# A change to a kernel

A Trainium2 kernel in Tile. Each change is traced through the code before it is run; then its result is given, and at the end why.

## The inputs

From the reference program:

~~~python
D_MODEL = 2048
BATCH = 1
SEQ = 256
DEPTH = 2
CHUNK = 64
EPS = 1e-6
N_EVEN = (DEPTH + 1) // 2
N_ODD = DEPTH // 2
GM_BLOCK = 128
GM_GROUPS = 8
GM_WIDTH = D_MODEL
GM_GROUP_DIM = GM_WIDTH // GM_GROUPS
SSM_D_INNER = D_MODEL
SSM_HEAD_DIM = 64
SSM_HEADS = SSM_D_INNER // SSM_HEAD_DIM
SSM_GROUPS = 4
SSM_HEADS_PER_GROUP = SSM_HEADS // SSM_GROUPS
SSM_STATE = 128
SSM_CONV = 4
SSM_CHUNK = CHUNK
SSM_CONV_DIM = SSM_D_INNER + 2 * SSM_GROUPS * SSM_STATE
EVEN_IN = 2 * GM_WIDTH + SSM_D_INNER + SSM_CONV_DIM + SSM_HEADS
EVEN_MIX = GM_WIDTH + SSM_D_INNER
MLA_HEADS = 16
MLA_Q_RANK = 512
MLA_KV_RANK = 512
MLA_NOPE = 128
MLA_ROPE = 64
MLA_V = 128
MLA_QK = MLA_NOPE + MLA_ROPE
ODD_IN = MLA_Q_RANK + MLA_KV_RANK + MLA_ROPE
ATTN_BLOCK = 128
ROPE_THETA = 10000.0
MAX_OFFSET_CHUNKS = 64
D_FF = 5632
FFN_CONV = 3
kernel_name = "hybrid_gmlp_ssd_mla_convffn"
~~~

The reference program's inputs, by name, type and shape:

~~~text
x: float32 [1, 256, 2048]
positions: int32 [1, 256]
norm_mix: float32 [2, 2048]
norm_ffn: float32 [2, 2048]
norm_final: float32 [2048]
ev_w_in: float32 [1, 2048, 9248]
ev_gm_ln_g: float32 [1, 8, 256]
ev_gm_ln_b: float32 [1, 8, 256]
ev_gm_ws: float32 [1, 8, 128, 128]
ev_gm_bs: float32 [1, 8, 128]
ev_conv_w: float32 [1, 4, 3072]
ev_conv_b: float32 [1, 3072]
ev_dt_bias: float32 [1, 32]
ev_a_log: float32 [1, 32]
ev_d_skip: float32 [1, 32]
ev_ssm_norm_w: float32 [1, 2048]
ev_w_out: float32 [1, 4096, 2048]
od_w_in: float32 [1, 2048, 1088]
od_q_norm: float32 [1, 512]
od_kv_norm: float32 [1, 512]
od_w_uq: float32 [1, 512, 3072]
od_w_ukv: float32 [1, 512, 4096]
od_w_o: float32 [1, 2048, 2048]
ff_w_up: float32 [2, 2048, 11264]
ff_conv_w: float32 [2, 3, 5632]
ff_conv_b: float32 [2, 5632]
ff_w_down: float32 [2, 5632, 2048]
~~~

## The kernel

This version passes the check below.

~~~python
import math
from contextlib import ExitStack
import numpy as np
import concourse.bass as bass
import concourse.tile as tile
from concourse import mybir
from concourse._compat import with_exitstack
F32 = mybir.dt.float32
F32R = mybir.dt.float32r
I32 = mybir.dt.int32
AF = mybir.ActivationFunctionType
ALU = mybir.AluOpType
AX = mybir.AxisListType
P = 128
D = 2048
S = 256
KD = D // P
FF = 5632
KF = FF // P
EPS = 1e-6
ZW = 416
SCALE = 192 ** -0.5
NEG = -1e30
MAGIC = 12582912.0
WARM = 6
TWO_PI = 2.0 * math.pi
C1 = 6.28125
C2 = float(np.float32(np.float32((TWO_PI - C1) * 2 ** 18).astype(np.int64) / 2 ** 18))
C3 = float(np.float32(TWO_PI - C1 - C2))
def stat_stream(w, cols=None, front=0):
    if cols is not None:
        w = w[:, cols]
    k, n = w.shape
    t = w.reshape(k // P, P, n // P, P).transpose(2, 0, 1, 3)
    if front:
        a = t[:front]
        t = np.concatenate([a[:, :-2].reshape(-1, P, P), a[:, -2:].reshape(-1, P, P), t[front:].reshape(-1, P, P)])
    t = t.reshape(-1, 8, P, P)
    return np.ascontiguousarray(t.transpose(0, 2, 1, 3)).reshape(-1, P, 1024)
def mov_stream(w, cw):
    k, n = w.shape
    t = w.reshape(k // 256, 2, P, n // cw, cw).transpose(3, 0, 2, 1, 4)
    return np.ascontiguousarray(t).reshape(-1, P, 2 * cw)
def feat(v):
    return np.ascontiguousarray(v.reshape(-1, P).T)
VEC = {}
def pack_vectors(parts):
    off, cols = 0, []
    for name, a in parts:
        VEC[name] = off
        cols.append(feat(a))
        off += cols[-1].shape[1]
    return np.ascontiguousarray(np.concatenate(cols, 1))
def shape_constants():
    i = np.arange(P)
    ident = np.eye(P)
    tri = (i[:, None] <= i[None, :]).astype(float)
    negm = np.where(i[:, None] <= i[None, :], 0.0, NEG)
    ones = np.ones((P, P))
    m0 = np.where(i[None, :] // 64 <= i[:, None] // 64, 0.0, NEG)
    m1 = np.concatenate([np.zeros((P, P)), m0], 1)
    sign = np.where(i % 64 < 32, 1.0, -1.0)[:, None]
    sel = np.zeros((P, 32))
    for h in range(32):
        sel[h, h] = sel[h + 32, h] = 1.0
    inv = (np.float32(10000.0) ** (-(np.arange(0, 64, 2, dtype=np.float32)) / np.float32(64)))
    invf = np.tile(inv.astype(np.float32), 4)[:, None]
    parts = [("ident", ident), ("tri", tri), ("negm", negm), ("ones", ones), ("mask", np.concatenate([m0, m1], 1)),
             ("sign", sign), ("sel", sel), ("invf", invf)]
    off, offs = 0, {}
    for n, a in parts:
        offs[n] = (off, off + a.shape[1])
        off += a.shape[1]
    return np.concatenate([a for _, a in parts], 1).astype(np.float32), offs
CONST, COFF = shape_constants()
@with_exitstack
def trunk(ctx: ExitStack, tc: tile.TileContext, a, out):
    nc = tc.nc
    V, G, A = nc.vector, nc.gpsimd, nc.scalar
    cp = ctx.enter_context(tc.tile_pool(name="cp", bufs=1))
    wp = ctx.enter_context(tc.tile_pool(name="wp", bufs=3))
    sp = ctx.enter_context(tc.tile_pool(name="sp", bufs=61))
    tp = ctx.enter_context(tc.tile_pool(name="tp", bufs=10))
    mp = ctx.enter_context(tc.tile_pool(name="mp", bufs=4))
    pa = ctx.enter_context(tc.tile_pool(name="pa", bufs=4, space=bass.MemoryType.PSUM))
    pm = ctx.enter_context(tc.tile_pool(name="pm", bufs=4, space=bass.MemoryType.PSUM))
    cnt = [0]
    def nm(s):
        cnt[0] += 1
        return f"{s}_{cnt[0]}"
    def slot(dt=F32):
        return sp.tile([P, 512], dt, tag="s2k", name=nm("s"))
    def tmp(dt=F32):
        return tp.tile([P, S], dt, tag="t1k", name=nm("t"))
    def tiny(shape, tag, bufs=4):
        return mp.tile(shape, F32, tag=tag, name=nm(tag), bufs=bufs)
    pin = tc.keep_in_program_order
    def behind_of(i, first):
        tc.add_manual_dep(i.ins, first.ins.name,
                          mybir.DependencyInfo(mybir.DependencyClass.NoSync, mybir.DependencyReason.DATA),
                          reason="order")
    keep = lambda i: i
    def mm(*args, **kw):
        return nc.tensor.matmul(*args, **kw)
    def tr(*args):
        return nc.tensor.transpose(*args)
    def acc():
        return pa.tile([P, 512], F32, tag="acc", name=nm("acc"))
    def pmis():
        return pm.tile([P, 512], F32, tag="ms", name=nm("ms"))
    seq = []
    def add(name, first=0):
        ap = a[name]
        for u in range(first, ap.shape[0]):
            seq.append((ap, u, ap.shape[2]))
    for u in range(8):
        seq.append((a["z0"], u, a["z0"].shape[2]))
        if u % 4 == 2:
            seq += [(a["bc"], 2 * n + u // 4, 1024) for n in range(2)]
    add("x")
    for n in (4, 2, 5, 3, 6, 7):
        seq += [(a["bc"], 2 * n + i, 1024) for i in range(2)]
    for c in range(4):
        for u in range(8):
            seq.append((a["v"], c * 8 + u, 1024))
        for u in range(8):
            seq.append((a["u"], c * 8 + u, 1024))
    for n in ("z1", "wout", "up0", "down0", "win1", "uv", "qk", "wo", "up1", "down1"):
        add(n)
    AHEAD, LOADS = 2, 3
    ready = []
    raws = []
    xt = []
    st = {"load": 0, "conv": 0, "cur": -1, "pos": 8}
    def load():
        i = st["load"]
        if i >= len(seq):
            return
        st["load"] += 1
        ap, u, wd = seq[i]
        raw = wp.tile([P, 1024], F32, tag="raw", name=nm("raw"), bufs=4)[:, :wd]
        if i == 0:
            for t in range(2):
                nc.sync.dma_start(out=h2[0][:, t * S:(t + 1) * S], in_=a["x0"][0][:, t * S:(t + 1) * S])
                nc.sync.dma_start(out=raw[:, t * ZW:(t + 1) * ZW], in_=ap[u][:, t * ZW:(t + 1) * ZW])
        else:
            nc.sync.dma_start(out=raw, in_=ap[u])
        raws.append(raw)
        if ap is a["z0"] and u:
            nc.sync.dma_start(out=h2[u], in_=a["x0"][u])
        if 11 <= i < 15:
            for q in range(2 * i - 22, 2 * i - 20):
                xt.append(slot())
                pin(nc.sync.dma_start(out=xt[-1], in_=a["xt"][:, q * 512:(q + 1) * 512]))
        if i == 15:
            pin(nc.sync.dma_start(out=con, in_=a["con"]))
        if i == 16:
            pin(nc.sync.dma_start(out=row, in_=a["row"].partition_broadcast(P)))
            pin(nc.sync.dma_start(out=vec[:, KD:], in_=a["vec"][:, KD:]))
    def convert():
        i = st["conv"]
        if i >= len(seq):
            return
        st["conv"] += 1
        raw, wd = raws[i], seq[i][2]
        raws[i] = None
        hi = wp.tile([P, 1024], F32R, tag="hi", name=nm("hi"))
        lo = wp.tile([P, 1024], F32R, tag="lo", name=nm("lo"))
        n = 2 if i < 2 else 1
        for c in range(n):
            q = slice(c * wd // n, (c + 1) * wd // n)
            (pin if 14 <= i < 18 else keep)(A.copy(out=hi[:, q], in_=raw[:, q]))
            V.tensor_tensor(lo[:, q], raw[:, q], hi[:, q].bitcast(F32), op=ALU.subtract)
        ready.append((hi, lo))
    def next_unit():
        st["cur"] += 1
        while st["load"] <= st["cur"] + LOADS and st["load"] < len(seq):
            load()
        while st["conv"] <= st["cur"] + min(AHEAD, st["cur"]) and st["conv"] < len(seq):
            convert()
        u = ready[st["cur"]]
        ready[st["cur"]] = None
        return u
    cur = [None]
    def next_tile():
        if st["pos"] == 8:
            cur[0] = next_unit()
            st["pos"] = 0
        p = st["pos"]
        st["pos"] += 1
        return cur[0][0][:, p * P:(p + 1) * P], cur[0][1][:, p * P:(p + 1) * P]
    bg = []
    def tick():
        while bg:
            try:
                next(bg[0])
                return
            except StopIteration:
                bg.pop(0)
    def flush():
        while bg:
            tick()
    def wstat(kt, xs):
        ps = acc()
        part(ps, kt, xs, 0, kt)
        return ps
    def part(ps, kt, xs, k0, k1):
        for k in range(k0, k1):
            hi, lo = next_tile()
            mm(ps, hi, xs[k], start=(k == 0), stop=False)
            mm(ps[:, :S], lo, xs[k][:, :S], start=False, stop=(k == kt - 1))
            if k % 2 == 1:
                tick()
    def astat(kt, xs, cw, stagger=False):
        pst = [acc(), acc()]
        group = []
        for k in range(0, kt, 2):
            hi, lo = next_unit()
            group += [(k + i, t, hi[:, i * cw:(i + 1) * cw], lo[:, i * cw:(i + 1) * cw]) for i in range(2) for t in range(2)]
            if stagger and kt - 6 <= k < kt - 2:
                continue
            if stagger and k == kt - 2:
                group.sort(key=lambda q: q[1])
            for q, t, wh, wl in group:
                xh = xs[q][:, t * P:(t + 1) * P]
                xl = xs[q][:, S + t * P:S + (t + 1) * P]
                mm(pst[t][:, :cw], xh, wh, start=(q == 0), stop=False)
                mm(pst[t][:, :cw], xh, wl, start=False, stop=False)
                mm(pst[t][:, :cw], xl, wh, start=False, stop=(q == kt - 1))
                tick()
            group = []
        return pst
    def comb(ps, hold=keep, b=None):
        b = tmp() if b is None else b
        hold(A.copy(out=b, in_=ps[:, S:]))
        V.tensor_tensor(b, ps[:, :S], b, op=ALU.add)
        return b
    def split(src, scale=None, dst=None):
        x = slot(F32R) if dst is None else dst
        if scale is None:
            A.copy(out=x[:, :S], in_=src)
            V.tensor_tensor(x[:, S:], src, x[:, :S].bitcast(F32), op=ALU.subtract)
        else:
            A.activation(x[:, :S], src, AF.Identity, bias=0.0, scale=scale)
            V.scalar_tensor_tensor(x[:, S:], src, scale, x[:, :S].bitcast(F32), op0=ALU.mult, op1=ALU.subtract)
        return x
    def newton(y, v, t):
        V.tensor_scalar(y.bitcast(I32), v.bitcast(I32), -0.5, 1597463007.0, op0=ALU.mult, op1=ALU.add)
        for _ in range(3):
            V.tensor_tensor(t, y, y, op=ALU.mult)
            V.scalar_tensor_tensor(t, t, -0.5, v, op0=ALU.mult, op1=ALU.mult)
            V.scalar_tensor_tensor(y, t, 1.5, y, op0=ALU.add, op1=ALU.mult)
    def rsqrt(v, shape, tag):
        y = tiny(shape, tag + "y")
        t = tiny(shape, tag + "t")
        newton(y, v, t)
        return y
    warm = cp.tile([P, 512], mybir.dt.bfloat16, name="warm")
    V.memset(warm, 0.0)
    con = cp.tile([P, CONST.shape[1]], F32, name="con")
    vec = cp.tile([P, a["vec"].shape[1]], F32, name="vec")
    nc.scalar.dma_start(out=vec[:, :KD], in_=a["vec"][:, :KD])
    A.activation(warm[:, :8], warm[:, :8], AF.Exp, bias=0.0, scale=1.0)
    wps = pmis()
    for i in range(WARM):
        mm(wps, warm[:, 128:256], warm, start=True, stop=True)
    h2 = [cp.tile([P, 512], F32, name=f"h{m}") for m in range(KD // 2)]
    h = [h2[m // 2][:, (m % 2) * S:(m % 2 + 1) * S] for m in range(KD)]
    def C(name):
        o = COFF[name]
        return con[:, o[0]:o[1]]
    def vc(name, i):
        o = VEC[name] + i
        return vec[:, o:o + 1]
    ident, ones = C("ident"), C("ones")
    def factor(ss, n):
        rt = token_factor(ss, n)
        return (rt,) + on_all(rt)
    def token_factor(ss, n):
        v = tiny([P, 2], "rv")
        V.tensor_scalar(v, ss, 1.0 / n, EPS, op0=ALU.mult, op1=ALU.add)
        return rsqrt(v, [P, 2], "rn")
    def on_all(rt):
        ps2 = pmis()
        for t in range(2):
            mm(ps2[:, t * P:(t + 1) * P], rt[:, t:t + 1].to_broadcast([P, P]), ident, start=True, stop=True)
        R = mp.tile([P, S], F32, tag="R", name=nm("R"), bufs=2)
        A.copy(out=R, in_=ps2[:, :S])
        return R, ps2[:, :S]
    class Sq:
        def __init__(self):
            self.parts = []
            self.acc = None
        def add(self, src, last=False):
            eng = V if last else G
            q = tmp()
            eng.tensor_tensor(q, src, src, op=ALU.mult)
            if last:
                eng.tensor_tensor(self.acc, self.acc, q, op=ALU.add)
            elif self.acc is None:
                self.acc = mp.tile([P, S], F32, tag="sqacc", name=nm("sqacc"), bufs=1)
                self.parts.append(self.acc)
                eng.tensor_copy(out=self.acc, in_=q)
            else:
                eng.tensor_tensor(self.acc, self.acc, q, op=ALU.add)
        def by_steps(self, n, box, key, wait):
            ps = pmis()
            for t in range(2):
                for i, p in enumerate(self.parts):
                    mm(ps[:, t:t + 1], p[:, t * P:(t + 1) * P], ones[:, :1], start=(i == 0), stop=(i == len(self.parts) - 1))
            rt = token_factor(ps[:, :2], n)
            for _ in range(wait):
                yield
            box[key] = on_all(rt)[0]
            yield
        def spread(self, n):
            ps = pmis()
            for i, p in enumerate(self.parts):
                mm(ps[:, :S], ones, p, start=(i == 0), stop=(i == len(self.parts) - 1))
            R = mp.tile([P, S], F32, tag="R", name=nm("R"), bufs=2)
            v = tmp()
            V.tensor_scalar(v, ps[:, :S], 1.0 / n, EPS, op0=ALU.mult, op1=ALU.add)
            newton(R, v, tmp())
            return R
    def pending(sq, n=D, wait=6, small=False):
        box = {}
        def gen():
            for _ in range(wait):
                yield
            if small:
                yield from sq.by_steps(n, box, "v", 8)
                return
            box["v"] = sq.spread(n)
            yield
        bg.append(gen())
        return box
    class Lazy(list):
        def __init__(self, f):
            self.f, self.got = f, {}
        def __getitem__(self, i):
            if i not in self.got:
                self.got[i] = self.f(i)
            return self.got[i]
    xs = Lazy(lambda m: split(h[m], vc("nm0", m)))
    row = cp.tile([P, 96], F32, name="row")
    selr = cp.tile([P, 32], F32R, name="selr")
    wsT = [slot(), slot()]
    bs = [slot(), slot()]
    rw = [slot(), slot()]
    def small_loads():
        for i in range(2):
            pin(nc.gpsimd.dma_start(out=wsT[i], in_=a["wsT"][:, i * 512:(i + 1) * 512]))
            G.memset(wsT[i].rearrange("p (g i) -> p g i", g=4)[64:, :, :64], 0.0)
            pin(nc.gpsimd.dma_start(out=bs[i], in_=a["bs"][:, i * 512:(i + 1) * 512].partition_broadcast(P)))
            yield
    def rowsums():
        for i in range(2):
            ps = pmis()
            mm(ps, ones, wsT[i], start=True, stop=True)
            A.copy(out=rw[i], in_=ps)
            yield
    cosT = cp.tile([P, S], F32, name="cosT")
    sinT = cp.tile([P, S], F32, name="sinT")
    def rope_tables():
        yield
        pi = tmp(I32)
        nc.sync.dma_start(out=pi, in_=a["pos"].partition_broadcast(P))
        ang = tmp()
        pin(V.tensor_copy(out=ang, in_=pi))
        V.tensor_scalar(ang, ang, C("invf"), None, op0=ALU.mult)
        kk = tmp()
        V.tensor_scalar(kk, ang, 1.0 / TWO_PI, None, op0=ALU.mult)
        V.tensor_scalar(kk, kk, MAGIC, MAGIC, op0=ALU.add, op1=ALU.subtract)
        for c in (C1, C2, C3):
            V.scalar_tensor_tensor(ang, kk, -c, ang, op0=ALU.mult, op1=ALU.add)
        V.tensor_scalar(ang, ang, 3.1415925, -3.1415925, op0=ALU.min, op1=ALU.max)
        yield
        ab = tmp()
        A.activation(ab, ang, AF.Abs, bias=0.0, scale=1.0)
        V.tensor_scalar(ab, ab, -1.0, math.pi / 2, op0=ALU.mult, op1=ALU.add)
        A.activation(sinT, ang, AF.Sin, bias=0.0, scale=C("sign"))
        A.activation(cosT, ab, AF.Sin, bias=0.0, scale=1.0)
        yield
    dtt = cp.tile([P, 2, 32], F32, name="dtt")
    cum = cp.tile([P, 2, 32], F32, name="cum")
    w0 = cp.tile([P, 32], F32, name="w0")
    e1 = cp.tile([P, 32], F32, name="e1")
    cst = cp.tile([P, S], F32R, name="cst")
    def gate_z(pst, c, hold=keep):
        o = []
        for t in range(2):
            gz = slot()
            hold(A.activation(gz[:, :ZW], pst[t][:, :ZW], AF.Silu, bias=0.0, scale=rt[:, t:t + 1]))
            o.append(gz)
        return o
    BEHIND = 4
    pst, psb = [acc(), acc()], [acc(), acc()]
    ss = tiny([P, 2, 4], "xss", 1)
    bu = [None, None]
    def b_step(n, k):
        hi, lo = bu[n]
        o = (k % 8) * P
        mm(psb[n], hi[:, o:o + P], xs[k], start=(k == 0), stop=False)
        mm(psb[n][:, :S], lo[:, o:o + P], xs[k][:, :S], start=False, stop=(k == KD - 1))
    for k in range(KD):
        if k % 2 == 0:
            hi, lo = next_unit()
        o = (k % 2) * ZW
        for t in range(2):
            xh = xs[k][:, t * P:(t + 1) * P]
            xl = xs[k][:, S + t * P:S + (t + 1) * P]
            mm(pst[t][:, :ZW], xh, hi[:, o:o + ZW], start=(k == 0), stop=False)
            mm(pst[t][:, :ZW], xh, lo[:, o:o + ZW], start=False, stop=False)
            mm(pst[t][:, :ZW], xl, hi[:, o:o + ZW], start=False, stop=(k == KD - 1))
        if k >= BEHIND:
            if (k - BEHIND) % 8 == 0:
                bu = [next_unit(), next_unit()]
            for n in range(2):
                b_step(n, k - BEHIND)
    Bm, Cm = [], []
    for g in range(4):
        Bm.append(slot())
    for n in range(2):
        for k in range(KD - BEHIND, KD):
            b_step(n, k)
        comb(psb[n], pin, Bm[n][:, :S])
    def square(i):
        pin(A.activation(xt[i], xt[i], AF.Square, bias=0.0, scale=1.0, accum_out=ss[:, i // 4, i % 4:i % 4 + 1]))
    def squares():
        for i in range(8):
            square(i)
            yield
            yield
    bg.append(squares())
    waiting = [(j, comb(wstat(KD, xs))) for j in range(3)]
    flush()
    sums = tiny([P, 2], "xsum", 1)
    V.tensor_reduce(out=sums, in_=ss, op=ALU.add, axis=AX.X)
    rt, R, _ = factor(sums, D)
    bg.append(small_loads())
    xdt = tiny([P, 2, 32], "xdt", 1)
    for t in range(2):
        V.scalar_tensor_tensor(xdt[:, t, :], pst[t][:, :32], rt[:, t:t + 1], row[:, 0:32], op0=ALU.mult, op1=ALU.add)
    e = tiny([P, 2, 32], "de", 1)
    ea = tiny([P, 32], "ea", 1)
    A.activation(e, xdt, AF.Abs, bias=0.0, scale=1.0)
    A.activation(e, e, AF.Exp, bias=0.0, scale=-1.0)
    pin(A.activation(ea, row[:, 32:64], AF.Exp, bias=0.0, scale=1.0))
    gz0 = gate_z(pst, 0, pin)
    dad = tiny([P, 2, 2, 32], "dad", 1)
    def dt_prep():
        s3 = [P, 2, 32]
        z = tiny(s3, "dz", 1)
        V.tensor_scalar(z, e, 2.0, None, op0=ALU.add)
        V.reciprocal(z, z)
        yield
        V.tensor_tensor(z, z, e, op=ALU.mult)
        z2 = tiny(s3, "dz2", 1)
        V.tensor_tensor(z2, z, z, op=ALU.mult)
        q = tiny(s3, "dq", 1)
        V.tensor_scalar(q, z2, 1.0 / 17.0, None, op0=ALU.mult)
        for n in (15, 13, 11, 9, 7, 5, 3):
            V.scalar_tensor_tensor(q, q, 1.0 / n, z2, op0=ALU.add, op1=ALU.mult)
            if n % 4 == 3:
                yield
        V.scalar_tensor_tensor(q, q, 1.0, z, op0=ALU.add, op1=ALU.mult)
        V.tensor_scalar(z2, xdt, 0.0, None, op0=ALU.max)
        V.scalar_tensor_tensor(dtt, q, 2.0, z2, op0=ALU.mult, op1=ALU.add)
        yield
        for t in range(2):
            for r in range(2):
                V.scalar_tensor_tensor(dad[:, t, r, :], dtt[:, t, :], -1.0, ea, op0=ALU.mult, op1=ALU.mult)
        pin(V.tensor_copy(out=selr, in_=C("sel")))
        pin(V.tensor_scalar(cst[64:], con[64:, :S], 0.0, None, op0=ALU.mult))
        yield
    def dt_sums():
        ps = pmis()
        for t in range(2):
            mm(ps[:, t * 32:(t + 1) * 32], C("tri"), dad[:, t, 0, :], start=True, stop=True)
        mm(ps[:, 64:96], ones, dad[:, 0, 0, :], start=True, stop=True)
        V.tensor_copy(out=cum.rearrange("p a b -> p (a b)"), in_=ps[:, :64])
        A.activation(e1, cum[:, 1, :], AF.Exp, bias=0.0, scale=1.0)
        V.tensor_tensor(w0, ps[:, 64:96], cum[:, 0, :], op=ALU.subtract)
        A.activation(w0, w0, AF.Exp, bias=0.0, scale=1.0)
        V.tensor_tensor(w0, w0, dtt[:, 0, :], op=ALU.mult)
        yield
        ps = pmis()
        for t in range(2):
            mm(ps[:64, t * P:(t + 1) * P], dad[:, t].rearrange("p a b -> p (a b)"), C("tri"), start=True, stop=True)
        A.copy(out=cst[:64], in_=ps[:64, :S])
        V.tensor_tensor(cst[32:64, :], ps[32:64, :S], cst[32:64, :].bitcast(F32), op=ALU.subtract)
        yield
    bg.append(dt_prep())
    def conv_tile(b, wname, n, width, taps, bias):
        o = tmp()
        A.activation(o, b, AF.Identity, bias=bias, scale=taps[width - 1])
        for i in range(1, width):
            V.scalar_tensor_tensor(o[:, i:], b[:, :S - i], taps[width - 1 - i], o[:, i:], op0=ALU.mult, op1=ALU.add)
        return o
    def post(j, b, dst):
        G.tensor_tensor(b, b, R, op=ALU.mult)
        o = conv_tile(b, "cw", j, 4, [vc(f"cw{i}", j) for i in range(4)], vc("cb", j))
        A.activation(dst, o, AF.Silu, bias=0.0, scale=1.0)
    cbs = []
    def cb_gen(g):
        for _ in range(12):
            yield
        ps = pmis()
        B_, C_ = Bm[g][:, :S], Bm[g][:, S:]
        mm(ps[:, :S], B_[:, :P], C_, start=True, stop=True)
        mm(ps[:, S:S + P], B_[:, P:], C_[:, P:], start=True, stop=True)
        t = slot()
        A.copy(out=t[:, :384], in_=ps[:, :384])
        cbs.append(t)
        yield
    xtm = [[None] * 4, [None] * 4]
    def x_transpose(g, tiles):
        for _ in range(10):
            yield
        for t in range(2):
            ps = pmis()
            for i in range(4):
                tr(ps[:, i * P:(i + 1) * P], tiles[i][:, t * P:(t + 1) * P], ident)
            yield
            d = slot()
            (A.copy if t else V.tensor_copy)(out=d, in_=ps)
            xtm[t][g] = d
            yield
    def behind():
        j, b = waiting.pop(0)
        n = j - 16
        if n < 0:
            d = tmp()
            post(j, b, d)
            tiles.append(d)
            if j % 4 == 3:
                bg.append(x_transpose(j // 4, tiles[-4:]))
                if j == 7:
                    bg.append(dt_sums())
                if j == 11:
                    bg.append(rowsums())
        elif n < 4:
            post(j, b, Bm[n][:, :S])
        else:
            post(j, b, Bm[n - 4][:, S:])
            bg.append(cb_gen(n - 4))
    tiles = []
    for j in list(range(3, 16)) + [20, 18, 21, 19, 22, 23]:
        behind()
        waiting.append((j, comb(wstat(KD, xs))))
        if j in (7, 11):
            n = (j - 7) // 4
            post(16 + n, Bm[n][:, :S], Bm[n][:, :S])
    while waiting:
        behind()
    ys = [[None] * 4, [None] * 4]
    def bc3(ap):
        return ap.unsqueeze(2).to_broadcast([P, 8, 64])
    def v3(ap):
        return ap.rearrange("p (h d) -> p h d", h=8)
    def ssd(g):
        cb = cbs[g]
        h0 = 8 * g
        Ms = []
        xdd = slot()
        G.tensor_tensor(v3(xdd), v3(xtm[0][g]), bc3(w0[:, h0:h0 + 8]), op=ALU.mult)
        for t in range(2):
            y = slot()
            G.tensor_tensor(v3(y), v3(xtm[t][g]), bc3(row[:, 64 + h0:64 + h0 + 8]), op=ALU.mult)
            ys[t][g] = y
        psy = None
        for hp in range(4):
            ps = pmis()
            for i in range(2):
                hh = h0 + 2 * hp + i
                mm(ps[:, i * S:(i + 1) * S], selr[:, hh:hh + 1].to_broadcast([P, P]), cst, start=True, stop=True)
            yield
            ar = slot()
            for i in range(2):
                hh = h0 + 2 * hp + i
                for t in range(2):
                    o = i * S + t * P
                    V.scalar_tensor_tensor(ar[:, o:o + P], ps[:, o:o + P], cum[:, t, hh:hh + 1], C("negm"),
                                           op0=ALU.subtract, op1=ALU.add)
            A.activation(ar, ar, AF.Exp, bias=0.0, scale=1.0)
            for i in range(2):
                hh = h0 + 2 * hp + i
                for t in range(2):
                    o = i * S + t * P
                    V.scalar_tensor_tensor(ar[:, o:o + P], ar[:, o:o + P], dtt[:, t, hh:hh + 1],
                                           cb[:, 2 * t * P:2 * t * P + P], op0=ALU.mult, op1=ALU.mult)
            Ms.append(ar)
            yield
            yield
            if hp == 0:
                psy = [pmis(), pmis()]
            for i in range(2):
                e = 2 * hp + i
                for t in range(2):
                    o = i * S + t * P
                    mm(psy[t][:, e * 64:(e + 1) * 64], ar[:, o:o + P], xtm[t][g][:, e * 64:(e + 1) * 64],
                             start=True, stop=True)
            yield
        pso = pmis()
        mm(pso, cb[:, P:2 * P], xdd, start=True, stop=True)
        yield
        for t in range(2):
            V.tensor_tensor(ys[t][g], psy[t], ys[t][g], op=ALU.add)
        V.tensor_tensor(v3(xdd), v3(pso), bc3(e1[:, h0:h0 + 8]), op=ALU.mult)
        G.tensor_tensor(ys[1][g], ys[1][g], xdd, op=ALU.add)
        yield
    ya, late = [], []
    def gated(c, ct, psu, gv):
        j = 4 * c + ct
        g8 = 2 * c + ct // 2
        psg = pmis()
        go = (g8 % 4) * P
        for t in range(2):
            mm(psg[:, t * P:(t + 1) * P], gv[t][:, ct * P:(ct + 1) * P], wsT[g8 // 4][:, go:go + P], start=True, stop=True)
        b2 = tiny([P, P], "b2", 1)
        V.scalar_tensor_tensor(b2, rw[g8 // 4][:, go:go + P], vc("lnb", j), bs[g8 // 4][:, go:go + P],
                               op0=ALU.mult, op1=ALU.add)
        gt = tmp()
        V.scalar_tensor_tensor(gt.rearrange("p (t i) -> p t i", t=2), psg[:, :S].rearrange("p (t i) -> p t i", t=2),
                               vc("lng", j), b2.unsqueeze(1).to_broadcast([P, 2, P]), op0=ALU.mult, op1=ALU.add)
        b = comb(psu)
        G.tensor_tensor(b, b, R, op=ALU.mult)
        A.activation(b, b, AF.Gelu_apprx_tanh, bias=0.0, scale=1.0)
        G.tensor_tensor(b, b, gt, op=ALU.mult)
        ya.append(split(b))
    for c in range(4):
        bg.append(ssd(c))
        pst = astat(KD, xs, 512)
        gv = []
        mv = tiny([P, 4, 2], "mv", 2)
        for t in range(2):
            g_ = slot()
            A.activation(g_, pst[t], AF.Gelu_apprx_tanh, bias=0.0, scale=rt[:, t:t + 1])
            gv.append(g_)
            for i in range(2):
                stt = tiny([P, 6], "bns")
                V.bn_stats(out=stt, in_=g_[:, i * S:(i + 1) * S])
                V.bn_aggr(out=mv[:, 2 * t + i, :], in_=stt)
        vv = tiny([P, 4], "lnv", 2)
        V.tensor_scalar(vv, mv[:, :, 1], EPS, None, op0=ALU.add)
        rs = rsqrt(vv, [P, 4], "ln")
        for t in range(2):
            for i in range(2):
                q = 2 * t + i
                V.tensor_scalar(gv[t][:, i * S:(i + 1) * S], gv[t][:, i * S:(i + 1) * S], mv[:, q, 0:1], rs[:, q:q + 1],
                                op0=ALU.subtract, op1=ALU.mult)
        for ct in range(4):
            psu = wstat(KD, xs)
            if late:
                gated(*late.pop())
            late.append((c, ct, psu, gv))
    gated(*late.pop())
    flush()
    yb = [None] * 16
    def finish_group(g):
        ss = tiny([P, 2], "gss", 2)
        for t in range(2):
            jk = slot()
            A.activation(jk, ys[t][g], AF.Square, bias=0.0, scale=1.0, accum_out=ss[:, t:t + 1])
        V.tensor_scalar(ss, ss, 1.0 / 512, EPS, op0=ALU.mult, op1=ALU.add)
        r = rsqrt(ss, [P, 2], "gn")
        for t in range(2):
            V.tensor_scalar(ys[t][g], ys[t][g], r[:, t:t + 1], None, op0=ALU.mult)
        for _ in range(12 if g < 3 else 6):
            yield
        for i in range(2):
            ps = pmis()
            for k in range(2):
                for t in range(2):
                    tr(ps[:, k * S + t * P:k * S + (t + 1) * P], ys[t][g][:, (2 * i + k) * P:(2 * i + k + 1) * P], ident)
            yield
            for k in range(2):
                j = 4 * g + 2 * i + k
                yb[j] = split(ps[:, k * S:(k + 1) * S], vc("snw", j))
            yield
    for c in range(5):
        gz = gz0 if c == 0 else gate_z(astat(KD, xs, ZW), c)
        lo_, hi_ = max(ZW * c - 32, 0), ZW * c + ZW - 32
        for g in range(lo_ // 512, (hi_ - 1) // 512 + 1):
            s0, s1 = max(lo_, g * 512), min(hi_, g * 512 + 512)
            o = s0 - (ZW * c - 32)
            for t in range(2):
                yv = ys[t][g][:, s0 - g * 512:s1 - g * 512]
                (G if t else V).tensor_tensor(yv, yv, gz[t][:, o:o + s1 - s0], op=ALU.mult)
            if s1 == g * 512 + 512:
                bg.append(finish_group(g))
    def residual(kt, xin, wname, front=0):
        sq = Sq()
        nxt = []
        early = []
        for m in range(front):
            early.append(acc())
            part(early[m], kt, xin, 0, kt - 2)
        if front:
            flush()
        for m in range(KD):
            if m < front:
                ps = early[m]
                part(ps, kt, xin, kt - 2, kt)
            else:
                ps = wstat(kt, xin)
            if m == 0:
                flush()
            V.tensor_tensor(h[m], ps[:, :S], h[m], op=ALU.add)
            V.tensor_tensor(h[m], ps[:, S:], h[m], op=ALU.add)
            nxt.append(split(h[m], vc(wname, m)))
            sq.add(h[m], m == KD - 1)
        return nxt, sq
    def mix_in(i):
        if i < 16:
            return ya[i]
        while yb[i - 16] is None:
            tick()
        return yb[i - 16]
    def ffn(xs, sq, lay):
        box = pending(sq)
        act = []
        for j in range(KF):
            psg = wstat(KD, xs)
            psv = wstat(KD, xs)
            if j == 0:
                flush()
                R = box["v"]
                if lay == 0:
                    bg.append(rope_tables())
            b = comb(psg)
            G.tensor_tensor(b, b, R, op=ALU.mult)
            o = conv_tile(b, "fw", j, 3, [vc(f"fw{lay}{i}", j) for i in range(3)], vc(f"fb{lay}", j))
            A.activation(o, o, AF.Gelu_apprx_tanh, bias=0.0, scale=1.0)
            G.tensor_tensor(o, o, R, op=ALU.mult)
            v = comb(psv)
            V.tensor_tensor(o, o, v, op=ALU.mult)
            act.append(split(o))
        return act
    xs, sq = residual(32, Lazy(mix_in), "nf0")
    xs, sq = residual(KF, ffn(xs, sq, 0), "nm1")
    box = pending(sq, wait=5, small=True)
    ckv, cq, sk, sqq = [], [], Sq(), Sq()
    kr = slot()[:, :S]
    krope = slot()
    G.memset(krope[64:, :S], 0.0)
    G.memset(krope[:64, S:], 0.0)
    def scaled(ps, d):
        b = comb(ps)
        G.tensor_tensor(d, b, box["v"], op=ALU.mult)
    def normed(tiles, s, wname, dst, wait):
        for _ in range(wait):
            yield
        yield from s.by_steps(512, box, wname, 8)
        R2 = box[wname]
        for i in range(4):
            V.tensor_tensor(tiles[i][:, S:], tiles[i][:, :S], R2, op=ALU.mult)
            yield
            dst.append(split(tiles[i][:, S:], vc(wname, i)))
            yield
    def roped(x, o):
        G.tensor_tensor(o, x, cosT, op=ALU.mult)
        t = tmp()
        for i, q in enumerate((0, 64, 32, 96)):
            d = q ^ 32
            (V if i < 2 else G).tensor_tensor(t[d:d + 32], x[q:q + 32], sinT[q:q + 32], op=ALU.mult)
        V.tensor_tensor(o, o, t, op=ALU.add)
    ckvn, cqn = [], []
    def latent_out(i, ps):
        if i == 4:
            scaled(ps, kr)
            ro = tmp()
            roped(kr, ro)
            for e in range(2):
                A.copy(out=krope[e * 64:(e + 1) * 64, e * S:(e + 1) * S], in_=ro[e * 64:(e + 1) * 64])
            return
        tiles, s = (ckv, sk) if i < 4 else (cq, sqq)
        tiles.append(slot())
        scaled(ps, tiles[-1][:, :S])
        last = len(tiles) == 4
        s.add(tiles[-1][:, :S], last)
        if last:
            bg.append(normed(tiles, s, *(("kvn", ckvn, 6) if i < 4 else ("qn", cqn, 8))))
    held = None
    for i in range(9):
        ps = wstat(KD, xs)
        if i == 1:
            flush()
        if held is not None:
            latent_out(*held)
        held = (i, ps)
    latent_out(*held)
    vt = [[], []]
    for c in range(4):
        pst = astat(4, ckvn, 512)
        for t in range(2):
            d = slot()
            (A.copy if t else V.tensor_copy)(out=d, in_=pst[t])
            vt[t].append(d)
    flush()
    ox = [None] * 16
    HALF = ((0, P), (P, S))
    def scores(hh, qr, qn, kk):
        ps = pmis()
        r0 = (hh % 2) * S
        for t, (o, n) in enumerate(HALF):
            mm(ps[:, o:o + n], qn[:, t * P:(t + 1) * P], kk[:, :n], start=True, stop=False)
            mm(ps[:, o:o + n], qr[:, t * P:(t + 1) * P], krope[:, r0:r0 + n], start=False, stop=True)
        sc = slot()
        V.tensor_tensor(sc[:, :384], ps[:, :384], C("mask"), op=ALU.add)
        mx = tiny([P, 2], "mx")
        sm = tiny([P, 2], "sm")
        for t, (o, n) in enumerate(HALF):
            V.tensor_reduce(out=mx[:, t:t + 1], in_=sc[:, o:o + n], op=ALU.max, axis=AX.X)
        V.tensor_scalar(mx, mx, -SCALE, None, op0=ALU.mult)
        for t, (o, n) in enumerate(HALF):
            A.activation(sc[:, o:o + n], sc[:, o:o + n], AF.Exp, bias=mx[:, t:t + 1], scale=SCALE, accum_out=sm[:, t:t + 1])
        V.reciprocal(sm, sm)
        for t, (o, n) in enumerate(HALF):
            V.tensor_scalar(sc[:, o:o + n], sc[:, o:o + n], sm[:, t:t + 1], None, op0=ALU.mult)
        return sc
    def turn(sc):
        pt = pmis()
        for i in range(3):
            tr(pt[:, i * P:(i + 1) * P], sc[:, i * P:(i + 1) * P], ident)
        A.copy(out=sc[:, :384], in_=pt[:, :384])
    def values(hh, sc):
        po = pmis()
        vh = [vt[t][hh // 4][:, (hh % 4) * P:(hh % 4 + 1) * P] for t in range(2)]
        mm(po[:, :P], vh[0], sc[:, :P], start=True, stop=True)
        mm(po[:, P:S], vh[0], sc[:, P:S], start=True, stop=False)
        mm(po[:, P:S], vh[1], sc[:, S:384], start=False, stop=True)
        ox[hh] = split(po[:, :S])
    pair = {}
    def step(kind, j):
        if not 0 <= j < 8:
            return
        p = pair[j]
        for e in range(2):
            hh = 2 * j + e
            if kind == "s":
                p["sc"].append(scores(hh, p["qr"], p["q"][e], p["k"][e]))
            elif kind == "v":
                values(hh, p["sc"][e])
        if kind == "v":
            del pair[j]
    def fm(xin):
        ps = wstat(4, xin)
        d = slot()[:, :S]
        A.copy(out=d, in_=ps[:, S:])
        V.tensor_tensor(d, ps[:, :S], d, op=ALU.add)
        return d
    for j in range(8):
        pair[j] = p = {"sc": [], "q": [], "k": []}
        xr = comb(wstat(4, cqn))
        if j > 1:
            turn(pair[j - 2]["sc"][1])
        p["q"].append(fm(cqn))
        step("s", j - 1)
        p["qr"] = slot()[:, :S]
        roped(xr, p["qr"])
        p["q"].append(fm(cqn))
        step("v", j - 2)
        p["k"].append(fm(ckvn))
        p["k"].append(fm(ckvn))
        if j:
            turn(pair[j - 1]["sc"][0])
    def drain():
        yield
        turn(pair[6]["sc"][1])
        yield
        step("s", 7)
        yield
        yield
        step("v", 6)
        for _ in range(7):
            yield
        turn(pair[7]["sc"][0])
        yield
        yield
        turn(pair[7]["sc"][1])
        for _ in range(5):
            yield
        step("v", 7)
        yield
    bg.append(drain())
    xs, sq = residual(16, ox, "nf1", front=3)
    act = ffn(xs, sq, 1)
    ht = [[], []]
    nw = []
    def by_token():
        for c in range(4):
            nw.append(slot())
            pin(nc.gpsimd.dma_start(out=nw[c], in_=a["nfin"][:, c * 512:(c + 1) * 512].partition_broadcast(P)))
            for t in range(2):
                ps = pmis()
                for i in range(4):
                    tr(ps[:, i * P:(i + 1) * P], h[4 * c + i][:, t * P:(t + 1) * P], ident)
                yield
                ht[t].append(slot())
                A.copy(out=ht[t][c], in_=ps)
                yield
    bg.append(by_token())
    ss = [tiny([P, 4], f"fss{t}", 1) for t in range(2)]
    ps3 = [tiny([P, 1], f"fps{t}", 1) for t in range(2)]
    def store(t, c, o):
        (nc.gpsimd if t and c == 1 else nc.sync).dma_start(out=out[4 * t + c], in_=o)
    for c in range(4):
        last = c == 3
        pst = astat(KF, act, 512, last)
        if c == 0:
            flush()
        for t in range(2):
            o = ht[t][c]
            total = V.tensor_tensor(o, pst[t], o, op=ALU.add)
            jk = slot()
            A.activation(jk, o, AF.Square, bias=0.0, scale=1.0, accum_out=ss[t][:, c:c + 1])
            if last:
                ow = slot()
                V.tensor_tensor(ow, o, nw[c], op=ALU.mult)
                ht[t][c] = ow
            else:
                G.tensor_tensor(o, o, nw[c], op=ALU.mult)
            if c == 2:
                V.tensor_tensor(ps3[t], ss[t][:, 0:1], ss[t][:, 1:2], op=ALU.add)
                V.tensor_tensor(ps3[t], ps3[t], ss[t][:, 2:3], op=ALU.add)
                V.tensor_scalar(ps3[t], ps3[t], 0.5 / D, 0.5 * EPS, op0=ALU.mult, op1=ALU.add)
    for t in range(2):
        hv, y, u = (tiny([P, 1], f"f{q}{t}") for q in "hyu")
        V.scalar_tensor_tensor(hv, ss[t][:, 3:4], 0.5 / D, ps3[t], op0=ALU.mult, op1=ALU.add)
        V.tensor_scalar(y.bitcast(I32), hv.bitcast(I32), -0.5, 1593268703.0 - 2.0 ** 31, op0=ALU.mult, op1=ALU.add)
        for _ in range(3):
            V.scalar_tensor_tensor(u, y, y, hv, op0=ALU.mult, op1=ALU.mult)
            V.scalar_tensor_tensor(y, u, 1.5, y, op0=ALU.subtract, op1=ALU.mult)
        for c in (0, 1, 2, 3):
            o = ht[t][c]
            if c == 1 or (c == 0 and t == 0):
                A.activation(o, o, AF.Identity, bias=0.0, scale=y)
            else:
                i = V.tensor_scalar(o, o, y, None, op0=ALU.mult)
                if t == 0:
                    behind_of(i, total)
            store(t, c, o)
def kernel(x, positions, norm_mix, norm_ffn, norm_final,
           ev_w_in, ev_gm_ln_g, ev_gm_ln_b, ev_gm_ws, ev_gm_bs,
           ev_conv_w, ev_conv_b, ev_dt_bias, ev_a_log, ev_d_skip, ev_ssm_norm_w, ev_w_out,
           od_w_in, od_q_norm, od_kv_norm, od_w_uq, od_w_ukv, od_w_o,
           ff_w_up, ff_conv_w, ff_conv_b, ff_w_down):
    import concourse.bacc as bacc
    from concourse.bass_utils import run_bass_kernel_spmd
    ar = np.arange
    f = {k: np.asarray(v) for k, v in locals().items() if hasattr(v, "shape")}
    w = f["ev_w_in"][0]
    u0, v0, z0, b0 = 0, 2048, 4096, 6144
    dt0 = b0 + 3072
    zdt = np.concatenate([w[:, dt0:dt0 + 32], w[:, z0:z0 + 2048]], 1)
    zs = mov_stream(zdt, ZW)
    wi = f["od_w_in"][0]
    krc = np.concatenate([ar(1024, 1088), ar(1024, 1088)])
    win_cols = np.concatenate([ar(512, 1024), krc, ar(0, 512)])
    ukv = f["od_w_ukv"][0]
    vcols = np.concatenate([ar(256 * h + 128, 256 * h + 256) for h in range(16)])
    qkcols = []
    for j in range(8):
        for h in (2 * j, 2 * j + 1):
            qkcols.append(ar(192 * h + 128, 192 * h + 192))
        for h in (2 * j, 2 * j + 1):
            qkcols.append(ar(192 * h, 192 * h + 128))
        for h in (2 * j, 2 * j + 1):
            qkcols.append(3072 + ar(256 * h, 256 * h + 128))
    qkcols = np.concatenate(qkcols)
    upc = np.concatenate([np.concatenate([ar(P * j, P * j + P), FF + ar(P * j, P * j + P)]) for j in range(KF)])
    parts = [("nm0", f["norm_mix"][0]), ("nm1", f["norm_mix"][1]), ("nf0", f["norm_ffn"][0]), ("nf1", f["norm_ffn"][1]),
             ("nfin", f["norm_final"]), ("cb", f["ev_conv_b"][0]), ("snw", f["ev_ssm_norm_w"][0]),
             ("qn", f["od_q_norm"][0]), ("kvn", f["od_kv_norm"][0]),
             ("lng", f["ev_gm_ln_g"][0].reshape(-1)), ("lnb", f["ev_gm_ln_b"][0].reshape(-1))]
    parts += [(f"cw{i}", f["ev_conv_w"][0, i]) for i in range(4)]
    for lay in range(2):
        parts += [(f"fw{lay}{i}", f["ff_conv_w"][lay, i]) for i in range(3)]
        parts += [(f"fb{lay}", f["ff_conv_b"][lay])]
    arrays = {
        "x0": np.ascontiguousarray(f["x"][0].T.reshape(8, 2, P, S).transpose(0, 2, 1, 3)).reshape(8, P, 512),
        "xt": np.ascontiguousarray(f["x"][0].reshape(2, P, D).transpose(1, 0, 2)).reshape(P, 2 * D),
        "pos": np.ascontiguousarray(f["positions"].reshape(1, S)),
        "vec": pack_vectors(parts),
        "con": CONST,
        "row": np.ascontiguousarray(np.concatenate([f["ev_dt_bias"], f["ev_a_log"], f["ev_d_skip"]], 1)),
        "wsT": np.ascontiguousarray(f["ev_gm_ws"][0].transpose(2, 0, 1)).reshape(P, 1024),
        "bs": np.ascontiguousarray(f["ev_gm_bs"][0].reshape(1, 1024)),
        "nfin": np.ascontiguousarray(f["norm_final"].reshape(1, D)),
        "z0": zs[:8], "z1": zs[8:],
        "bc": stat_stream(w, ar(b0 + 2048, b0 + 3072)),
        "x": stat_stream(w, ar(b0, b0 + 2048)),
        "v": mov_stream(w[:, v0:v0 + 2048], 512),
        "u": stat_stream(w, ar(u0, u0 + 2048)),
        "wout": stat_stream(f["ev_w_out"][0]),
        "win1": stat_stream(wi, win_cols),
        "uv": mov_stream(ukv[:, vcols], 512),
        "qk": stat_stream(np.concatenate([f["od_w_uq"][0], ukv], 1), qkcols),
        "wo": stat_stream(f["od_w_o"][0], front=3),
    }
    for lay in range(2):
        arrays[f"up{lay}"] = stat_stream(f["ff_w_up"][lay], upc)
        arrays[f"down{lay}"] = mov_stream(f["ff_w_down"][1], 512) if lay else stat_stream(f["ff_w_down"][0])
    nc = bacc.Bacc("TRN2", target_bir_lowering=False, num_devices=1)
    aps = {k: nc.dram_tensor("in_" + k, v.shape, mybir.dt.from_np(v.dtype), kind="ExternalInput").ap()
           for k, v in arrays.items()}
    o = nc.dram_tensor("out_h", (8, P, 512), F32, kind="ExternalOutput").ap()
    with tile.TileContext(nc) as tc:
        trunk(tc, aps, o)
    r = run_bass_kernel_spmd(nc, [{"in_" + k: v for k, v in arrays.items()}], core_ids=[0])
    t = np.asarray(r.results[0]["out_h"]).reshape(2, 4, P, 512)
    return np.ascontiguousarray(t.transpose(0, 2, 1, 3)).reshape(1, S, D)
~~~

## The check

Each version is built for the chip and then run in the instruction-level simulator with its race detector on. The run must end, and the outputs must be finite and agree with the reference within bounds. A version can fail by a data race, a semaphore race, a deadlock, NaN or inf, wrong values, a read of memory that it has not written, or a refusal by the build. The simulator fills memory that was never written with NaN and refuses most reads of bytes that still belong to an earlier tile. Tile gives a tile its slot at its first write; tiles of one tag take their slots in the order in which the code first writes them, while other ready work may be reordered; a deadlock over slots is found when the kernel is built. The race detector takes semaphore waits and drains, with what follows from them, as order. Queue order serves between TensorE's matmuls and transposes, except in the row-tile case below; on another engine it does not order a compute instruction's write after an earlier compute instruction's read, whatever the distance. It also counts as data races, when nothing orders them, two engines on one PSUM bank and 32-partition quadrant, reads included; two matmuls from different row tiles of one tiling mode into one bank and quadrant; and two Pool instructions in which different Q7 cores both read or both write the same 16 partitions, the cores being counted from each operand's start partition. A wait on an engine's compute instruction covers its earlier compute instructions. Most reads of SBUF or PSUM bytes last written under another tensor's name are refused, padding included.

## Change 1, to the kernel above

~~~diff
--- before.py
+++ after.py
@@ -402,7 +402,23 @@
         o = (k % 8) * P
         mm(psb[n], hi[:, o:o + P], xs[k], start=(k == 0), stop=False)
         mm(psb[n][:, :S], lo[:, o:o + P], xs[k][:, :S], start=False, stop=(k == KD - 1))
+    Bm, Cm = [], []
+    for g in range(4):
+        Bm.append(slot())
+    def b_steps(ks):
+        for k in ks:
+            if k % 8 == 0:
+                bu[:] = [next_unit(), next_unit()]
+            for n in range(2):
+                b_step(n, k)
+    FAST = {12: (8, 9, 10), 13: (11, 12, 13), 14: (14, 15)}
     for k in range(KD):
+        for q in (k, k + 1, k + 2 if k == KD - 3 else k):
+            xs[min(q, KD - 1)]
+        if k == KD - 2:
+            b_steps(FAST[k])
+            for n in range(2):
+                comb(psb[n], pin, Bm[n][:, :S])
         if k % 2 == 0:
             hi, lo = next_unit()
         o = (k % 2) * ZW
@@ -412,18 +428,8 @@
             mm(pst[t][:, :ZW], xh, hi[:, o:o + ZW], start=(k == 0), stop=False)
             mm(pst[t][:, :ZW], xh, lo[:, o:o + ZW], start=False, stop=False)
             mm(pst[t][:, :ZW], xl, hi[:, o:o + ZW], start=False, stop=(k == KD - 1))
-        if k >= BEHIND:
-            if (k - BEHIND) % 8 == 0:
-                bu = [next_unit(), next_unit()]
-            for n in range(2):
-                b_step(n, k - BEHIND)
-    Bm, Cm = [], []
-    for g in range(4):
-        Bm.append(slot())
-    for n in range(2):
-        for k in range(KD - BEHIND, KD):
-            b_step(n, k)
-        comb(psb[n], pin, Bm[n][:, :S])
+        if BEHIND <= k < KD - 2:
+            b_steps(FAST.get(k, (k - BEHIND,)))
     def square(i):
         pin(A.activation(xt[i], xt[i], AF.Square, bias=0.0, scale=1.0, accum_out=ss[:, i // 4, i % 4:i % 4 + 1]))
     def squares():
@@ -490,7 +496,6 @@
         A.copy(out=cst[:64], in_=ps[:64, :S])
         V.tensor_tensor(cst[32:64, :], ps[32:64, :S], cst[32:64, :].bitcast(F32), op=ALU.subtract)
         yield
-    bg.append(dt_prep())
     def conv_tile(b, wname, n, width, taps, bias):
         o = tmp()
         A.activation(o, b, AF.Identity, bias=bias, scale=taps[width - 1])
@@ -503,7 +508,7 @@
         A.activation(dst, o, AF.Silu, bias=0.0, scale=1.0)
     cbs = []
     def cb_gen(g):
-        for _ in range(12):
+        for _ in range(12 if g < 2 else 2):
             yield
         ps = pmis()
         B_, C_ = Bm[g][:, :S], Bm[g][:, S:]
@@ -535,15 +540,14 @@
             tiles.append(d)
             if j % 4 == 3:
                 bg.append(x_transpose(j // 4, tiles[-4:]))
-                if j == 7:
-                    bg.append(dt_sums())
-                if j == 11:
-                    bg.append(rowsums())
+                if j < 12:
+                    bg.append((dt_prep, dt_sums, rowsums)[j // 4]())
         elif n < 4:
             post(j, b, Bm[n][:, :S])
         else:
             post(j, b, Bm[n - 4][:, S:])
-            bg.append(cb_gen(n - 4))
+            if n < 6:
+                bg.append(cb_gen(n - 4))
     tiles = []
     for j in list(range(3, 16)) + [20, 18, 21, 19, 22, 23]:
         behind()
@@ -630,6 +634,8 @@
         ya.append(split(b))
     for c in range(4):
         bg.append(ssd(c))
+        if c == 0:
+            bg.extend(cb_gen(g) for g in (2, 3))
         pst = astat(KD, xs, 512)
         gv = []
         mv = tiny([P, 4, 2], "mv", 2)
~~~

### Trace

1. Hunks in order.
 - a) `Bm, Cm` and the four `slot()` calls move ahead of the z loop. `b_steps` and `FAST` are new. At the top of each trip the loop touches `xs[k]`, `xs[k+1]` and, at k = 13, `xs[15]`. At k = 14 it runs `b_steps((14, 15))` and two pinned `comb` calls into `Bm[0..1][:, :S]`. This concerns tags `s2k` and `acc`, `h2`, and the unit stream.
 - b) The old body after the z matmuls and the tail of four b steps go, and `b_steps(FAST.get(...))` comes in.
 - c) `bg.append(dt_prep())` is removed after `dt_sums`.
 - d) `cb_gen` waits 12 ticks for g < 2 and 2 otherwise.
 - e) `behind` queues `(dt_prep, dt_sums, rowsums)[j // 4]` at j = 3, 7, 11, and queues `cb_gen` only for n < 6.
 - f) `cb_gen(2)` and `cb_gen(3)` are queued after `ssd(0)`.

2. Does the unit order still match `seq`? `seq` begins z0_0, z0_1, z0_2, bc0, bc2, z0_3 to z0_6, bc1, bc3, z0_7, then x. In the new loop k = 0, 2, 4 take z0_0 to z0_2. At k = 4 `b_steps((0,))` takes bc0 and bc2. k = 6, 8, 10, 12 take z0_3 to z0_6. At k = 12 `FAST` starts with 8, and `k % 8 == 0` takes bc1 and bc3. At k = 14 the steps 14 and 15 take none, then z0_7 is taken. Every consumer receives its own unit.

3. Are all sixteen b steps issued once? k = 4 to 11 give 0 to 7, k = 12 gives 8, 9, 10, k = 13 gives 11, 12, 13, and k = 14 gives 14, 15. `start` falls at 0 and `stop` at 15, so `psb[n]` is complete when `comb` reads it. `comb` reads the `psb` banks, and the remaining z matmuls go to the separate `pst` tiles.

4. The early touch: who writes what `xs[...]` reads? `xs = Lazy(lambda m: split(h[m], vc("nm0", m)))`. `split` with a scale begins `A.activation(x[:, :S], src, AF.Identity, bias=0.0, scale=scale)`, so it reads `h[m]`, half of `h2[m // 2]`. `h2` is allocated as `cp.tile([P, 512], F32, name=f"h{m}")`, with no memset.
 The writers are in `load()`. For i == 0 it is `nc.sync.dma_start(out=h2[0][:, t * S:(t + 1) * S], in_=a["x0"][0]...)`. For later z0 units it is `nc.sync.dma_start(out=h2[u], in_=a["x0"][u])`.

5. First trip, k = 0. The tuple is (0, 1, 0), so `xs[0]` and `xs[1]` are built at once, before `if k % 2 == 0: hi, lo = next_unit()`. `load()` is called only from `next_unit`. Is there an earlier `next_unit`? The callers are `next_tile`, `astat`, `b_steps` and this loop. Before the loop the code has the warm-up matmuls on `warm`, the `vec` DMA, tile allocations and function definitions. None calls `next_unit`, and `bg` is empty. So `st["load"]` is 0 and no DMA into `h2[0]` has been traced when the splits of `h[0]` and `h[1]` are emitted.

6. Could Tile still place the DMA first? Dependencies are tracked from the traced access order. The DMA into `h2[0]` traced afterwards is a write after the activations' and subtractions' reads, so it is held behind them rather than placed ahead. Nothing in the printed lines reverses this. In the passing code `next_unit()` stood before the first `xs[k]`, which put the DMA before the read. The new lines invert exactly that pair for k = 0.
 The four reading instructions (ScalarE and VectorE, for m = 0 and 1) therefore take bytes of `h2[0]` that nothing wrote. With NaN fill this is a read of unwritten memory, and its results would go into `xs[0]` and `xs[1]`.

7. Do the other trips share it? At k = 1, `xs[2]` needs `h2[1]`. The first `next_unit` ran with cur = 0 and loaded i = 0 to 3, which covers z0_0 to z0_2 and `h2[0..2]`. That trip is in order. At k = 3, `xs[4]` needs `h2[2]`, also loaded. At k = 5, `xs[6]` needs `h2[3]`. cur is 4 after bc2, loads reach i = 7, and z0_3 is i = 5. At k = 13, `xs[14]` and `xs[15]` need `h2[7]`, loaded with z0_7 at i = 11. cur is 10, so loads reach 13. Only the first trip reads too early.

8. The scale operand: `vec[:, :KD]` is loaded by `nc.scalar.dma_start` before the loop, so that input is written. The suspicion is confined to `h2[0]`.

9. The moved background work. `dt_prep` is queued when `behind` handles j = 3, after `x_transpose(0)`. `dt_sums` follows at j = 7 and `rowsums` at j = 11. `bg` is served from the front, so `dtt`, `dad`, `selr` and `cst[64:]` are traced before `dt_sums` reads `dad` and `dtt` and before `ssd` reads `selr` and `cst`. `e`, `xdt` and `ea` are written before that queueing. Order holds here.

10. `cb_gen`. n = 4 and 5 queue g = 0 and 1 during the x/bc phase, ahead of `ssd(0)`, which reads `cbs[0]`. Then `ssd(0)`, `cb_gen(2)` and `cb_gen(3)` stand in the queue. `ssd(1)` comes behind them, so `cbs` fills in the order 0 to 3 before indices 2 and 3 are read. `Bm[2]` and `Bm[3]` are posted by j = 18, 19, 22 and 23, all before `while waiting: behind()` ends. `cb_gen` takes one `pmis` at a time, and `ssd` releases its own banks before the next generator starts. This place is sound.

11. Weighing. The stream order, b accumulation, queue moves and `cbs` order hold. The one fault is certain on every schedule: the top-of-loop `xs[min(q, KD - 1)]` at k = 0 reads `h2[0]` before `load()` has issued its DMA. It is met at the start of the run, before any z matmul, so the forecast is a read of memory never written. A refusal by the build of a tile read before its first write is the lesser alternative, and NaN further on would be a later sign of the same fault.

Verdict before the run: it reads memory that it has not written, or goes out of bounds (chance of passing: 4 in 100).

### Result

The version read memory that it had not written, or went out of bounds.

~~~text
RuntimeError: Attempt to read data for sbuf tensor h0_89 (id: 9) accessed memory that's uninitialized
~~~

## Trying a fix

Step 5 found it. The message's `h0_89` is likely `h2[0]`, the tile named `h0`; id 9 adds nothing needed here. The repair must leave both halves untouched until the first `next_unit()` has traced its load, so only trip zero needs a guard.

~~~diff
--- before.py
+++ after.py
@@ -414,5 +414,5 @@
     FAST = {12: (8, 9, 10), 13: (11, 12, 13), 14: (14, 15)}
     for k in range(KD):
-        for q in (k, k + 1, k + 2 if k == KD - 3 else k):
+        for q in (k, k + 1, k + 2 if k == KD - 3 else k) if k else ():
             xs[min(q, KD - 1)]
         if k == KD - 2:
~~~

At k = 0 the matmuls now build `xs[0]` after `next_unit()` has traced the loads of `h2[0]` to `h2[2]`; k = 1 builds `xs[1]` and `xs[2]`. Later touches stay behind their loads, up to unit 11 for `h2[7]`. No tile is added. The remaining risk is a fault in the moved `comb` calls or background generators, which the first error may have hidden; the unit and queue orders recount correctly. Chance of passing: 86 in 100.

The patched version passed the check.

The pass confirms that trip zero's early touch was the fault and bears out the forecast. The guard cures it: the splits of `h[0]` and `h[1]` are now traced after the load of `h2[0]` and so wait for it. The patched version was not run on a chip. It gives up only that trip's early building: `xs[0]` comes after `next_unit()` again, `xs[1]` at k = 1. Running trip zero's touch just below `next_unit()` would also put the load first.

## Why change 1 failed

The deciding rule, that a tile's writer must be traced before its reader, comes from the code and the message. In the passing kernel `next_unit()` stood above the first `xs[k]` and so protected it. A chip would be harmed too (not run): `Lazy` keeps the two splits of leftover bytes, and every projection that takes this first `xs` reads them.

The trace in hindsight. Step 5 decided the case and holds. Recounted, step 7 holds as well: loads reach unit 3 at k = 1, 7 at k = 5 and 13 at k = 13, so the first trip alone reads too early. The result bears out step 6, in that Tile did not place the load first, and rules out the lesser alternative of step 11, since the build did not refuse the kernel. The trace named no second fault, and none showed: the patched version keeps the moved queue entries, the `FAST` schedule and every touch from k = 1 on, and passed with them.

To carry over. When a lazily built value is touched earlier in a loop, check for every trip, the first above all, that the call which issues its source's load has already been made, since a load traced later is ordered after the read.
